# A change to a kernel

A Trainium2 kernel in raw Bass. Each change is traced through the code before it is run; then its result is given, and at the end why.

## The inputs

From the reference program:

~~~python
D_MODEL = 1024
BATCH = 1
SEQ = 128
DEPTH = 1
DEC_BATCH = 1
DEC_SEQ = 1024
PAST_LEN = 128
GRID_W = 64
H_A = 8
N_A = 64
D_A = H_A * N_A
H_B = 8
N_B = 64
D_B = H_B * N_B
LORA_W = 64
LORA_A = 64
LORA_G = 128
D_A_COLS = 3 * D_A + LORA_W + LORA_A + LORA_G
D_IN = D_A_COLS + 3 * D_B
WIN_R = 8
WIN_C = 16
N_EXPERTS = 16
EC_FACTOR = 2
D_EXPERT = 2816
RMS_EPS = 1e-6
GN_EPS = 64e-5
ATTN_SCALE = N_B ** -0.5
NEG_INF = -1e30
kernel_name = 'hybrid_rwkv7_natten_ec_diffusion_step'
_drawn_inputs = setup_inputs
def setup_inputs(seed: int = 0) -> dict:
    key = jax.random.key(seed)
    ks = jax.random.split(key, 40)
    nrm = lambda i, shape, s: jax.random.normal(ks[i], shape, jnp.float32) * s
    return {
        'x_prompt': nrm(0, (BATCH, SEQ, D_MODEL), 1.0),
        'x_sample': nrm(1, (DEC_BATCH, DEC_SEQ, D_MODEL), 1.0),
        'cache_na_k': nrm(2, (DEC_BATCH, DEPTH, PAST_LEN, H_B, N_B), 1.0),
        'cache_na_v': nrm(3, (DEC_BATCH, DEPTH, PAST_LEN, H_B, N_B), 1.0),
        'state_rwkv': nrm(4, (DEC_BATCH, DEPTH, 2, H_A, N_A, N_A), 0.5),
        'c': nrm(5, (DEC_BATCH, D_MODEL), 1.0),
        'c_ctx': nrm(6, (D_MODEL,), 1.0),
        'final_norm_g': 1.0 + nrm(7, (D_MODEL,), 0.05),
        'norm1_g': 1.0 + nrm(8, (DEPTH, D_MODEL), 0.05),
        'norm2_g': 1.0 + nrm(9, (DEPTH, D_MODEL), 0.05),
        'w_mod': nrm(10, (DEPTH, D_MODEL, 6 * D_MODEL), D_MODEL ** -0.5),
        'b_mod': nrm(11, (DEPTH, 6 * D_MODEL), 0.01),
        'w_in': nrm(12, (DEPTH, D_MODEL, D_IN), D_MODEL ** -0.5),
        'mu_prev': jax.random.uniform(ks[13], (DEPTH, D_A_COLS), jnp.float32, 0.0, 0.5),
        'mu_next': jax.random.uniform(ks[14], (DEPTH, D_A_COLS), jnp.float32, 0.0, 0.5),
        'w0': nrm(15, (DEPTH, 2, D_A), 0.5),
        'w_up': nrm(16, (DEPTH, 2, LORA_W, D_A), LORA_W ** -0.5),
        'a0': nrm(17, (DEPTH, 2, D_A), 0.5),
        'a_up': nrm(18, (DEPTH, 2, LORA_A, D_A), LORA_A ** -0.5),
        'g_up': nrm(19, (DEPTH, LORA_G, D_A), LORA_G ** -0.5),
        'k_k': 0.85 + nrm(20, (DEPTH, D_A), 0.05),
        'k_a': 1.0 + nrm(21, (DEPTH, D_A), 0.05),
        'r_k': nrm(22, (DEPTH, H_A, N_A), 0.1),
        'gn_g': 1.0 + nrm(23, (DEPTH, D_A), 0.05),
        'gn_b': nrm(24, (DEPTH, D_A), 0.01),
        'rpb': nrm(25, (DEPTH, H_B, 2 * WIN_R - 1, 2 * WIN_C - 1), 0.1),
        'w_out': nrm(26, (DEPTH, D_MODEL, D_MODEL), D_MODEL ** -0.5),
        'router': nrm(27, (DEPTH, D_MODEL, N_EXPERTS), D_MODEL ** -0.5),
        'e_gate': nrm(28, (DEPTH, N_EXPERTS, D_MODEL, D_EXPERT), D_MODEL ** -0.5),
        'e_up': nrm(29, (DEPTH, N_EXPERTS, D_MODEL, D_EXPERT), D_MODEL ** -0.5),
        'e_down': nrm(30, (DEPTH, N_EXPERTS, D_EXPERT, D_MODEL), D_EXPERT ** -0.5),
    }
def setup_inputs(seed=0):
    import zlib
    import numpy as np
    out = dict(_drawn_inputs(seed))
    spreads = {}
    factors = {'state_rwkv': 6.437, 'b_mod': 2.846, 'gn_g': 2.879, 'gn_b': 23.551, 'rpb': 3.77}
    for name, (base, spread) in spreads.items():
        noise = np.random.default_rng([zlib.crc32(name.encode()), seed]).standard_normal(out[name].shape)
        drawn = base * np.exp(spread * noise) if base else spread * noise
        out[name] = __import__('jax').numpy.asarray(drawn.astype(out[name].dtype))
    for name, factor in factors.items():
        out[name] = (out[name] * factor).astype(out[name].dtype)
    return out
~~~

## The kernel

This version passes the check below. Parts that the changes do not touch are left out, as marked.

~~~python
from contextlib import ExitStack
import concourse.bass as bass
from concourse import mybir
F32 = mybir.dt.float32
BF16 = mybir.dt.bfloat16
I32 = mybir.dt.int32
U32 = mybir.dt.uint32
ALU = mybir.AluOpType
ACT = mybir.ActivationFunctionType
AX = mybir.AxisListType
P = 128
D = 1024
KD = D // P
NS = 1024
NP = 128
NT = NS + NP
TILES = NT // P
HEADS = 8
HN = 64
DA = HEADS * HN
PAIRS = HEADS // 2
ACOLS = 3 * DA + 256
DIN = ACOLS + 3 * DA
GRID = 64
# ... lines 25 to 37 left out
PIECES = [(0, 512), (512, 512), (1024, 128)]
# ... lines 39 to 41 left out
class Chip:
# ... lines 43 to 45 left out
        self.bank = [ctx.enter_context(nc.psum_tensor(f"bank{i}", [P, 512], F32)) for i in range(8)]
    def sb(self, name, shape, dt=F32, ctx=None):
        return (ctx or self.ctx).enter_context(self.nc.sbuf_tensor(name, shape, dt))
    def sem(self, name):
        self.sems.append(self.nc.alloc_semaphore(name))
        return self.sems[-1]
    def hold(self, eng, sem, value):
        eng.wait_ge(sem, value)
        eng.sem_inc(self.passed, 1)
# ... lines 55 to 60 left out
    def __init__(self, eng, sem, chip=None):
        self.eng, self.sem, self.base, self.count, self.chip = eng, sem, 0, 0, chip
# ... lines 63 to 76 left out
    return bass.AP(tensor=ap.tensor, offset=row * P, ap=[[P, n], [1, P]])
def modulation(K, A):
    nc = K.nc
    CH = 512
    WB = 4
    NCH = 6 * D // CH
    ctx = ExitStack()
    with ctx:
# ... lines 85 to 87 left out
        sig = K.sb("cond_sig", [P, 16], ctx=ctx)
# ... lines 89 to 97 left out
        w_in = [K.sem(f"m_w_in{i}") for i in range(WB)]
# ... lines 99 to 109 left out
        with nc.Block() as block:
# ... lines 111 to 197 left out
            def _(act):
                act.wait_ge(vec_ok, 1)
                nc.scalar.activation(sig[:, :], K.vecT[:, V_C:V_C + 16], ACT.Sigmoid).then_inc(sig_ok, 1)
            @block.tensor
            def _(pe):
# ... lines 203 to 206 left out
                for c in range(NCH):
                    pe.wait_ge(w_in[c % WB], 16 * (c // WB + 1))
# ... lines 209 to 220 left out
def norm1(K, A):
    nc = K.nc
    ctx = ExitStack()
    with ctx:
# ... lines 225 to 229 left out
        sq_ok = K.sem("n1_sumsq")
# ... lines 231 to 237 left out
        with nc.Block() as block:
            @block.sync
            def _(sp):
                for i in range(TILES):
                    if i >= 3:
                        sp.wait_ge(xn_ok, i - 2)
                    src = A["x_sample"][0, i * P:(i + 1) * P, :] if i < 8 else A["x_prompt"][0, :, :]
                    sp.dma_start(xt[i % 3][:, :], src).then_inc(x_in[i % 3], 16)
            @block.scalar
            def _(act):
                def squares(i):
                    act.wait_ge(x_in[i % 3], 16 * (i // 3 + 1))
                    nc.scalar.activation(junk[:, :], xt[i % 3][:, :], ACT.Square,
                                         accum_out=ss[:, 0, i:i + 1]).then_inc(sq_ok, 1)
                    act.wait_ge(ms_ok, i + 1)
                    nc.scalar.activation(ss[:, 1, i:i + 1], ss[:, 2, i:i + 1], ACT.Sqrt).then_inc(rt_ok, 1)
                squares(0)
                for i in range(TILES):
# ... lines 256 to 259 left out
                    for k in range(4, 8):
                        last = nc.scalar.activation(K.hT[:, k, i * P:(i + 1) * P],
                                                    K.bank[4 + i % 4][:, (k - 4) * P:(k - 3) * P], ACT.Identity,
                                                    scale=K.s1[:, k, s:s + 1], bias=K.modT[:, SH1 * 8 + k, s:s + 1])
                    last.then_inc(a_ok, 1)
            @block.vector
            def _(dve):
                def normalise(i):
                    dve.wait_ge(sq_ok, i + 1)
                    nc.vector.tensor_scalar(ss[:, 2, i:i + 1], ss[:, 0, i:i + 1], 1.0 / D, EPS, ALU.mult,
                                            ALU.add).then_inc(ms_ok, 1)
                    dve.wait_ge(rt_ok, i + 1)
                    nc.vector.reciprocal(ss[:, 0, i:i + 1], ss[:, 1, i:i + 1]).then_inc(rc_ok, 1)
# ... lines 273 to 290 left out
            def _(pe):
                for i in range(TILES):
                    pe.wait_ge(xn_ok, i + 1)
                    if i >= 4:
                        pe.wait_ge(d_ok, i - 3)
                        pe.wait_ge(a_ok, i - 3)
                    for k in range(KD):
                        last = nc.tensor.transpose(K.bank[(0 if k < 4 else 4) + i % 4][:, (k % 4) * P:(k % 4 + 1) * P],
                                                   xn[i % 2][:, k * P:(k + 1) * P], K.ident[:, :])
                        if k % 4 == 3:
                            last.then_inc(t_ok, 1)
def rwkv(K, A):
    nc = K.nc
    ctx = ExitStack()
    PW = NT + 3
# ... lines 306 to 311 stand in the diff
            return K.sb("r_" + name, shape, dt, ctx=ctx)
        wblk = [sb(f"w{i}", [P, KD, P]) for i in range(2)]
        lora = sb("lora", [P, NT])
        sigg = sb("sigg", [P, NT])
        wup = [sb(f"wup{d}", [P, P]) for d in range(2)]
        gup = sb("gup", [P, P])
        pv = sb("pairvec", [P, 15])
        pc = sb("pairconst", [P, 4])
        lc = sb("loraconst", [P, 2])
        raw = sb("raw", [P, PW])
        r, k, v, kk, kds, t0, t1, sig, aa = (sb(n, [P, NT]) for n in
                                             ("r", "k", "v", "kk", "kds", "t0", "t1", "sig", "aa"))
        R, Q, B, KB = ([sb(f"{n}{d}", [P, NT]) for d in range(2)] for n in "RQBK")
# ... lines 325 to 335 left out
        S = [sb(f"S{d}", [P, P]) for d in range(2)]
        ST = [sb(f"ST{d}", [P, P]) for d in range(2)]
        bank = K.bank
        def sem(name):
            return K.sem("r_" + name)
        w_in = [sem(f"w_in{i}") for i in range(2)]
        up_in, st_in = sem("up_in"), sem("state_in")
        proj = sem("projected")
        rawd = sem("raw_copied")
# ... lines 345 to 357 stand in the diff
        mm, mm_ok, w0_ok = sem("M_psum"), sem("M_ok"), sem("W0_ok")
        xt, xt_ok, pps, p_ok = sem("XT_psum"), sem("XT_ok"), sem("PV_psum"), sem("PV_ok")
        ups, u_ok, ops, o_ok = sem("U_psum"), sem("U_ok"), sem("Y_psum"), sem("Y_ok")
# ... lines 361 to 367 stand in the diff
            return g if g == 8 or d == 0 else 7 - g
        with nc.Block() as block:
            @block.sync
            def _(sp):
# ... lines 372 to 382 stand in the diff
                        sp.dma_start(wup[d][HN:P, :], A["a_up"][0, d, :, bass.ds(p * P, P)]).then_inc(up_in, 16)
                    sp.dma_start(gup[:, :], A["g_up"][0, :, bass.ds(p * P, P)]).then_inc(up_in, 16)
                    for d in range(2):
                        for h in range(2):
# ... lines 387 to 392 stand in the diff
                            sp.dma_start(A["new_s"][0, 0, d, bass.ds(p * 2 + h, 1), :, :]
                                         .rearrange("a v k -> (a v) k"),
                                         ST[d][h * HN:(h + 1) * HN, h * HN:(h + 1) * HN]).then_inc(st_st, 16)
# ... lines 396 to 407 stand in the diff
                                                start=True, stop=True)
                    return last
# ... lines 410 to 445 stand in the diff
                            return p * (GR * per) + (g * per + i)
                        for d in range(2):
                            at = chunk_of(d, g) * P
                            for q, src in enumerate((Q[d], B[d], KB[d], v)):
# ... lines 450 to 452 left out
                        if g:
                            pe.wait_ge(o_ok, gv(2, 0))
# ... lines 455 to 537 left out
                            nc.tensor.matmul(bank[4 + d][:, 0:P], tok[d][:, 2, :], tok[d][:, 3, :],
                                             start=False, stop=True).then_inc(sps, 1)
                    pe.wait_ge(s_ok, p * NG + NG)
# ... lines 541 to 555 stand in the diff
                    for c, (at, m) in enumerate(PIECES):
                        dst = at + SAMPLE if at < NS else PROMPT
                        last = nc.scalar.activation(raw[:, dst:dst + m], bank[first + c][:, 0:m], ACT.Copy)
                    last.then_inc(rawd, 1)
                def full(out, first, func, **kw):
                    for c, (at, m) in enumerate(PIECES):
                        last = nc.scalar.activation(out[:, at:at + m], bank[first + c][:, 0:m], func, **kw)
# ... lines 563 to 568 stand in the diff
                act.wait_ge(shifted, 2)
                nc.scalar.activation(lora[0:HN, :], lora[0:HN, :], ACT.Tanh).then_inc(lora_ok, 1)
                act.wait_ge(proj, 2)
# ... lines 572 to 592 stand in the diff
                        nc.scalar.activation(B[d][:, :], t0[:, :], ACT.Exp, scale=DECAY)
# ... lines 594 to 599 stand in the diff
                        for d in range(2):
                            act.wait_ge(tr, gv(2, d + 1))
                            nc.scalar.activation(flat(tok[d][:, :, :]), bank[6 + d][:, :], ACT.Copy).then_inc(tr_ok, 1)
                        for lev in range(1, LV + 1):
                            for d in range(2):
                                act.wait_ge(tps, gv(2 * LV, 2 * (lev - 1) + d + 1))
                                dst = T[d] if lev == 1 else W[d]
                                nc.scalar.activation(flat(dst[:, :, :]), bank[4 + d][:, 0:2 * P],
                                                     ACT.Copy).then_inc(tt_ok, 1)
                        act.wait_ge(xt, gv(2, 2))
                        for d in range(2):
                            nc.scalar.activation(XT[d][:, :], bank[6][:, d * P:(d + 1) * P],
                                                 ACT.Copy).then_inc(xt_ok, 1)
                        for d in range(2):
                            act.wait_ge(ops, gv(2, d + 1))
# ... lines 615 to 626 stand in the diff
                V = nc.vector
                V.memset(raw[:, :], 0.0).then_inc(shifted, 1)
                V.memset(ST[0][:, :], 0.0)
                V.memset(ST[1][:, :], 0.0).then_inc(pair_ok, 1)
                link(V.tensor_tensor(lc[:, :], K.vecT[:, V_MUPL:V_MUPL + 2], K.vecT[:, V_MUNL:V_MUNL + 2], ALU.add))
                link(V.tensor_scalar(lc[:, :], lc[:, :], -1.0, 1.0, ALU.mult, ALU.add))
                def shift(out, c0, mp, mn):
                    for s, at, n in ((SAMPLE, 0, NS), (PROMPT, NS, NP)):
                        last = V.tensor_scalar(out[:, at:at + n], raw[:, s:s + n], c0, None, ALU.mult)
                    link(last)
                    for s, at, n in ((SAMPLE, 0, NS), (PROMPT, NS, NP)):
                        last = V.scalar_tensor_tensor(out[:, at:at + n], raw[:, s - 1:s - 1 + n], mp,
                                                      out[:, at:at + n], ALU.mult, ALU.add)
                    link(last)
                    for s, at, n in ((SAMPLE, 0, NS), (PROMPT, NS, NP)):
                        last = V.scalar_tensor_tensor(out[:, at:at + n], raw[:, s + 1:s + 1 + n], mn,
                                                      out[:, at:at + n], ALU.mult, ALU.add)
                    last.then_inc(shifted, 1)
                for i, out in enumerate((lora, sigg)):
                    dve.wait_ge(rawd, i + 1)
                    shift(out, lc[:, i:i + 1], K.vecT[:, V_MUPL + i:V_MUPL + i + 1],
# ... lines 648 to 650 left out
                with dve.Fori(0, PAIRS) as p:
                    link.enter(p, VL)
                    link(V.tensor_copy(pv[:, :], K.vecT[:, 0:60].rearrange("p (v q) -> p v q", q=PAIRS)
# ... lines 654 to 672 stand in the diff
                            link(V.tensor_tensor(t1[:, :], sig[:, :], t0[:, :], ALU.subtract))
                            link(V.tensor_tensor(wide(t1), wide(t1), tot(t0, P - 1).broadcast_to([P, TILES, P]), ALU.add))
                            cs, mi, to = t1, P // 2, 0
                        else:
                            cs, mi, to = t0, P // 2 - 1, P - 1
                        V.tensor_copy(mid[:, d, 0, :].unsqueeze(2), tot(cs, mi))
                        link(V.tensor_tensor(mid[:, d, 1, :].unsqueeze(2), tot(cs, to), tot(cs, mi), ALU.subtract))
                        if d == 0:
                            link(V.tensor_tensor(mid[:, d, 1, 0:7], mid[:, d, 1, 0:7], mid[:, d, 0, 1:8], ALU.add))
                        else:
                            link(V.tensor_tensor(mid[:, d, 1, 1:8], mid[:, d, 1, 1:8], mid[:, d, 0, 0:7], ALU.add))
# ... lines 684 to 702 stand in the diff
                        c = chunk_of(d, 0)
                        V.tensor_scalar(S[d][:, :], bank[6][:, d * P:(d + 1) * P], e1[:, d, c:c + 1], None,
                                        ALU.mult).then_inc(s_ok, 1)
                    for g in range(GR):
                        def gv(per, i, g=g):
                            return p * (GR * per) + (g * per + i)
# ... lines 709 to 713 left out
                        for d in range(2):
# ... lines 715 to 719 left out
                            V.tensor_tensor(W[d][:, :, :], W[d][:, :, :],
                                            K.ident[:, :].unsqueeze(1).broadcast_to([P, 2, P]), ALU.add).then_inc(w0_ok, 1)
# ... lines 722 to 739 left out
                        for d in range(2):
                            c = chunk_of(d, g)
                            dve.wait_ge(sps, gv(2, d + 1))
                            if g == GR - 2:
                                V.memset(S[d][:, :], 0.0).then_inc(s_ok, 1)
                                continue
                            V.tensor_scalar(S[d][:, :], S[d][:, :], e12[:, d, c:c + 1], None, ALU.mult)
# ... lines 747 to 773 stand in the diff
                    link.leave(PAIRS)
def attention(K, A):
# ... lines 776 to 789 left out
    with ctx:
        def sb(name, shape, dt=F32):
            return K.sb("t_" + name, shape, dt, ctx=ctx)
        def sem(name):
            return K.sem("t_" + name)
        wblk = [sb(f"w{i}", [P, KD, P]) for i in range(3)]
# ... lines 796 to 808 left out
        bank = K.bank
        w_in = [sem(f"w_in{i}") for i in range(3)]
        c_in = sem("cache_in")
        rp_in, sp_ok, tab_in, tab_ok, tab_base = sem("rpb_in"), sem("spread_ok"), sem("tab_in"), sem("tab_ok"), sem("prow_ok")
        proj, t_ps, t_ok = sem("proj"), sem("tok_psum"), sem("tok_ok")
# ... lines 814 to 818 left out
        o_ps, o_ok = sem("O_psum"), sem("O_ok")
        pair_ok = sem("pair_ok")
        w_in_v = A["w_in"].rearrange("l (k p) n -> p (l k) n", p=P)
# ... lines 822 to 827 left out
        with nc.Block() as block:
            @block.sync
            def _(sp):
# ... lines 831 to 837 left out
                with sp.Fori(0, PAIRS) as p:
                    sp.wait_ge(proj, p * 3 + 1)
                    for i in range(3):
                        sp.dma_start(wblk[i][:, :, :], w_in_v[:, :, bass.ds(p * P + (ACOLS + i * DA), P)])\
                          .then_inc(w_in[i], 16)
                    K.hold(sp, pair_ok, p + 1)
                    sp.dma_start(ckrow[:, :], A["cache_na_k"].rearrange("a b t h n -> (a b t) (h n)")
                                 [:, bass.ds(p * P, P)]).then_inc(c_in, 16)
                    sp.dma_start(cv[:, :], A["cache_na_v"].rearrange("a b t h n -> (a b t) (h n)")
                                 [:, bass.ds(p * P, P)]).then_inc(c_in, 16)
# ... lines 848 to 861 left out
            def _(pool):
                link = Link(pool, g_chain, K)
                pool.memset(prow[:, :], 0.0).then_inc(tab_base, 1)
                with pool.Fori(0, PAIRS) as p:
                    link.enter(p, 9)
                    K.hold(pool, tab_in, p * 64 + 64)
                    for half in range(2):
                        rows = slice(half * GRID, (half + 1) * GRID)
# ... lines 870 to 889 left out
            def _(pe):
                with pe.Fori(0, PAIRS) as p:
                    pe.wait_ge(pair_ok, p + 1)
                    for i in range(3):
# ... lines 894 to 896 left out
                        first = 0 if i != 1 else 3
# ... lines 898 to 970 left out
            def _(act):
                with act.Fori(0, PAIRS) as p:
# ... lines 973 to 992 left out
                    def normalised(i):
# ... lines 994 to 996 left out
                        nc.scalar.activation(pr[i % 3][:, 0:n], pr[i % 3][:, 0:n], ACT.Copy,
                                             scale=st[:, 2, i:i + 1]).then_inc(n_ok, 1)
# ... lines 999 to 1021 left out
            def _(dve):
# ... lines 1023 to 1027 left out
                with dve.Fori(0, PAIRS) as p:
# ... lines 1029 to 1069 left out
                    def reciprocal(i):
                        dve.wait_ge(e_ok, p * NU + (i + 1))
                        V.reciprocal(st[:, 2, i:i + 1], st[:, 1, i:i + 1]).then_inc(r_ok, 1)
# ... lines 1073 to 1088 left out
    return bass.AP(tensor=K.dram["mod_rows"].tensor, offset=(2 * KD * part + s) * P, ap=[[0, P], [2 * P, KD], [1, P]])
def output(K, A):
    nc = K.nc
    ctx = ExitStack()
    with ctx:
        def sb(name, shape, dt=F32):
            return K.sb("o_" + name, shape, dt, ctx=ctx)
        def sem(name):
            return K.sem("o_" + name)
# ... lines 1098 to 1107 left out
        bank = K.bank
        wo_in, row_in, x_in = [sem(f"wo_in{i}") for i in range(2)], sem("rows_in"), [sem(f"x_in{i}") for i in range(2)]
        v_chain, x2_ok, sq_ok, ms_ok, rt_ok, h2_ok = (sem(n) for n in ("dve_chain", "x2", "sumsq", "meansq", "root", "h2"))
        o_ps, h_ps, hta_ok, htv_ok, l_ps, max_ok, exp_ok, aff_ok, at_ps, at_ok = (
# ... lines 1112 to 1185 left out
            def _(act):
                for i in range(TILES):
                    act.wait_ge(x2_ok, i + 1)
                    nc.scalar.activation(junk[:, :], x2[:, i, :], ACT.Square, accum_out=st[:, 0, i:i + 1])\
                      .then_inc(sq_ok, 1)
                    act.wait_ge(ms_ok, i + 1)
                    nc.scalar.activation(st[:, 2, i:i + 1], st[:, 1, i:i + 1], ACT.Sqrt).then_inc(rt_ok, 1)
                    act.wait_ge(h_ps, i + 1)
                    nc.scalar.activation(h2T[:, 0:4, :].rearrange("p a b -> p (a b)"), bank[4][:, :], ACT.Copy)\
                      .then_inc(hta_ok, 1)
                    act.wait_ge(max_ok, i + 1)
                    nc.scalar.activation(aff[:, :], bank[6][:, 0:NE], ACT.Exp, bias=st[:, 3, i:i + 1],
                                         accum_out=st[:, 4, i:i + 1]).then_inc(exp_ok, 1)
                    act.wait_ge(at_ps, i + 1)
                    nc.scalar.activation(K.affT[:, i * P:(i + 1) * P], bank[7][0:NE, 0:P], ACT.Copy).then_inc(at_ok, 1)
# ... lines 1201 to 1267 left out
            def _(pe):
                pe.wait_ge(picked, 1)
                for j, src in enumerate((idxf, val)):
                    c = slice(j * NE, (j + 1) * NE)
                    nc.tensor.transpose(K.bank[0][:, c], src[:, 0:CAP], K.ident[0:NE, 0:NE])
                    last = nc.tensor.transpose(K.bank[1][0:CAPP, c], src[:, CAP:TOK], K.ident[0:NE, 0:NE])
                last.then_inc(turned, 1)
def experts(K, A):
    nc = K.nc
    ctx = ExitStack()
    DEPTH = 11
# ... lines 1279 to 1281 left out
    with ctx:
        def sb(name, shape, dt=F32):
            return K.sb("e_" + name, shape, dt, ctx=ctx)
        def sem(name):
            return K.sem("e_" + name)
# ... lines 1287 to 1299 left out
        bank = K.bank
        w_in = [sem(f"w_in{i}") for i in range(DEPTH)]
# ... lines 1302 to 1307 left out
        with nc.Block() as block:
            @block.sync
            def _(sp):
                gv = A["e_gate"].rearrange("l e (k p) f -> p (l e) k f", p=P)
                uv = A["e_up"].rearrange("l e (k p) f -> p (l e) k f", p=P)
                dv = A["e_down"].rearrange("l e (b p) n -> p (l e) b n", p=P)
                with sp.Fori(0, NE) as e:
                    for b in range(FB):
                        s = b % DEPTH
                        sp.wait_ge(used, e * FB + (b + 1))
                        sp.dma_start(wg[:, s, :, :], gv[:, bass.ds(e, 1), :, b * P:(b + 1) * P]
                                     .rearrange("p e k f -> p (e k) f")).then_inc(w_in[s], 16)
                        sp.dma_start(wu[:, s, :, :], uv[:, bass.ds(e, 1), :, b * P:(b + 1) * P]
                                     .rearrange("p e k f -> p (e k) f")).then_inc(w_in[s], 16)
                        sp.dma_start(wd[:, s, :], dv[:, bass.ds(e, 1), b, :].rearrange("p e n -> p (e n)"))\
                          .then_inc(w_in[s], 16)
# ... lines 1324 to 1423 left out
            def _(act):
# ... lines 1425 to 1437 left out
                def scaled(e):
                    act.wait_ge(free, e + 1)
                    act.wait_ge(i_ok, e + 2)
                    for j in range(2):
                        act.wait_ge(yp_ps, e * 2 + (j + 1))
                        nc.scalar.activation(yp[:, j * 512:(j + 1) * 512], bank[5][0:CAPP, :], ACT.Copy,
                                             scale=gcp[:, :]).then_inc(sa_ok, 1)
# ... lines 1445 to 1507 left out
def final(K, A):
    nc = K.nc
    ctx = ExitStack()
    with ctx:
        def sb(name, shape, dt=F32):
            return K.sb("f_" + name, shape, dt, ctx=ctx)
        def sem(name):
            return K.sem("f_" + name)
# ... lines 1516 to 1520 left out
        rows, f_in = sem("rows_in"), [sem(f"f_in{i}") for i in range(4)]
        chain, x_ok, sq_ok, ms_ok, rt_ok, y_ok = (sem(n) for n in ("chain", "x3", "sumsq", "meansq", "root", "y"))
# ... lines 1523 to 1525 left out
            def _(sp):
                for s in range(2):
                    sp.dma_start(gt2[:, s, :], mod_row(K, GT2, s)).then_inc(rows, 16)
                sp.dma_start(gf[:, :], bass.AP(tensor=A["final_norm_g"].tensor, offset=0, ap=[[0, P], [1, D]]))\
                  .then_inc(rows, 16)
                for i in range(TILES):
                    if i >= 4:
                        sp.wait_ge(y_st[i % 4], 16 * (i // 4))
                    src = K.dram["ffn"][i * P:(i + 1) * P, :] if i < 8 else K.dram["ffnp"][:, :]
                    sp.dma_start(f[i % 4][:, :], src).then_inc(f_in[i % 4], 16)
            @block.scalar
            def _(act):
                for i in range(TILES + 1):
                    if i < TILES:
                        act.wait_ge(x_ok, i + 1)
                        nc.scalar.activation(junk[:, :], K.x2[:, i, :], ACT.Square, accum_out=st[:, 0, i:i + 1])\
                          .then_inc(sq_ok, 1)
                        act.wait_ge(ms_ok, i + 1)
                        nc.scalar.activation(st[:, 2, i:i + 1], st[:, 1, i:i + 1], ACT.Sqrt).then_inc(rt_ok, 1)
                    if i:
                        t = i - 1
                        act.wait_ge(y_ok, t + 1)
                        dst = A["y_sample"][0, t * P:(t + 1) * P, :] if t < 8 else A["y_prompt"][0, :, :]
                        act.dma_start(dst, f[t % 4][:, :]).then_inc(y_st[t % 4], 16)
                for i in range(4):
                    act.wait_ge(y_st[i], 16 * len(range(i, TILES, 4)))
# ... lines 1552 to 1575 left out
        K = Chip(nc, ctx)
# ... lines 1577 to 1579 left out
        K.ident = K.sb("ident", [P, P])
        K.eps = K.sb("eps", [P, 3])
        K.zero = K.sb("zero", [P, D])
        K.vecT = K.sb("vecT", [P, V_ROWS])
        K.modT = K.sb("modT", [P, 16, 2])
        K.s1 = K.sb("s1", [P, KD, 2])
        K.affT = K.sb("affT", [NE, NT])
        K.idx = K.sb("idx", [P, NE + 1], U32)
        K.idxp = K.sb("idxp", [CAPP, NE + 1], U32)
        K.gate = K.sb("gate", [P, NE])
        K.gatep = K.sb("gatep", [CAPP, NE])
        big = K.sb("hT_x2", [P, KD * NT])
        K.hT = big[:, :].rearrange("p (k t) -> p k t", k=KD)
        K.x2 = big[:, :].rearrange("p (i n) -> p i n", i=TILES)
# ... lines 1594 to 1598 left out
                K.head_ones = K.sb("head_ones", [P, P], ctx=scan)
# ... lines 1600 to 1624 left out
def kernel(**inputs):
# ... lines 1626 to 1630 left out
    for name in _INS:
        a = np.ascontiguousarray(inputs[name])
        arrays["in_" + name] = a
        A[name] = nc.dram_tensor("in_" + name, a.shape, mybir.dt.from_np(a.dtype), kind="ExternalInput").ap()
    for name, shape in _OUTS:
        A[name] = nc.dram_tensor("out_" + name, shape, F32, kind="ExternalOutput").ap()
# ... lines 1637 to 1639 left out
~~~

## The check

Each version is built for the chip and then run in the instruction-level simulator with its race detector on. The run must end, and the outputs must be finite and agree with the reference within bounds. A version can fail by a data race, a semaphore race, a deadlock, NaN or inf, wrong values, a read of memory that it has not written, or a refusal by the build. The simulator fills memory that was never written with NaN and refuses most reads of bytes that still belong to an earlier tile. The race detector takes semaphore waits and drains, with what follows from them, as order. Queue order serves between TensorE's matmuls and transposes, except in the row-tile case below; on another engine it does not order a compute instruction's write after an earlier compute instruction's read, whatever the distance. It also counts as data races, when nothing orders them, two engines on one PSUM bank and 32-partition quadrant, reads included; two matmuls from different row tiles of one tiling mode into one bank and quadrant; and two Pool instructions in which different Q7 cores both read or both write the same 16 partitions, the cores being counted from each operand's start partition. A wait on an engine's compute instruction covers its earlier compute instructions. Most reads of SBUF or PSUM bytes last written under another tensor's name are refused, padding included.

## Change 1, to the kernel above

~~~diff
--- before.py
+++ after.py
@@ -306,6 +306,7 @@
     SAMPLE, PROMPT = 1, NS + 2
     LV = 6
     GR = TILES
+    ORDER = (1, 0, 2)
     BLK = 3 * PAIRS
     with ctx:
         def sb(name, shape, dt=F32):
@@ -345,13 +346,16 @@
         shifted = sem("shifted")
         lora_ok = sem("lora_ok")
         v_chain = sem("dve_chain")
-        sq_ok, norm_ps, norm_ok, norm_used = sem("ksq_ok"), sem("norm_psum"), sem("norm_ok"), sem("norm_used")
+        sq_ok, norm_ps, norm_ok, kk_ok = (sem(n) for n in ("ksq_ok", "norm_psum", "norm_ok", "kk_ok"))
+        bonus_ok, aa_used, aff_ok, kds_ok, rq_ok = (sem(n) for n in ("bonus_ok", "a_used", "kfactor_ok", "ksum_ok",
+                                                                     "RQ_ok"))
         gate_ps, gate_ok = sem("gate_psum"), sem("gate_ok")
         bonus_in, bonus_ps, y_sum = sem("bonus_in"), sem("bonus_psum"), sem("y_sum")
         mean_ps, centred, sqd = sem("mean_psum"), sem("centred"), sem("y_squared")
         var_ps, root_ok, prep_ok, pair_ok = sem("var_psum"), sem("root_ok"), sem("prep_ok"), sem("pair_ok")
+        pv_ok = sem("pairvec_ok")
         wg_ps, ag_ps, wg_ok, ag_ok = sem("wgate_psum"), sem("agate_psum"), sem("wgate_ok"), sem("agate_ok")
-        exps_in, exps_ok, gates_used = sem("exps_in"), sem("exps_ok"), sem("gates_used")
+        exps_in, exps_ok = sem("exps_in"), sem("exps_ok")
         st_t = sem("state_transposed")
         st_out, st_st = sem("state_out"), sem("state_stored")
         tr, tr_ok = sem("tokmajor_psum"), sem("tokmajor_ok")
@@ -361,7 +365,7 @@
         sps, s_ok = sem("S_psum"), sem("S_ok")
         tps, tt_ok = sem("T_psum"), sem("T_copied")
         xps, x_ok, yps, y_ok = sem("X_psum"), sem("X_ok"), sem("TX_psum"), sem("TX_ok")
-        VL = 76
+        VL = 66
         w_in_v = A["w_in"].rearrange("l (k p) n -> p (l k) n", p=P)
         NG = 2 * (GR + 1)
         def chunk_of(d, g):
@@ -372,11 +376,11 @@
                 for i in range(2):
                     c = (BLK + i) * P
                     sp.dma_start(wblk[i][:, :, :], w_in_v[:, :, c:c + P]).then_inc(w_in[i], 16)
+                sp.wait_ge(proj, 1)
+                sp.dma_start(wblk[0][:, :, :], w_in_v[:, :, DA:DA + P]).then_inc(w_in[0], 16)
                 with sp.Fori(0, PAIRS) as p:
-                    for i in range(3):
-                        sp.wait_ge(proj, p * 3 + (3 if i == 2 else 2))
-                        sp.dma_start(wblk[i % 2][:, :, :],
-                                     w_in_v[:, :, bass.ds(p * P + i * DA, P)]).then_inc(w_in[i % 2], 16)
+                    sp.wait_ge(proj, p * 3 + 2)
+                    sp.dma_start(wblk[1][:, :, :], w_in_v[:, :, bass.ds(p * P, P)]).then_inc(w_in[1], 16)
                     sp.wait_ge(pair_ok, p + 1)
                     for d in range(2):
                         sp.dma_start(wup[d][0:HN, :], A["w_up"][0, d, :, bass.ds(p * P, P)]).then_inc(up_in, 16)
@@ -387,6 +391,10 @@
                             sp.dma_start(ST[d][h * HN:(h + 1) * HN, h * HN:(h + 1) * HN],
                                          A["state_rwkv"][0, 0, d, bass.ds(p * 2 + h, 1), :, :]
                                          .rearrange("a v k -> (a v) k")).then_inc(st_in, 16)
+                    sp.wait_ge(proj, p * 3 + 3)
+                    sp.dma_start(wblk[0][:, :, :], w_in_v[:, :, bass.ds(p * P + 2 * DA, P)]).then_inc(w_in[0], 16)
+                    sp.wait_ge(proj, p * 3 + 5)
+                    sp.dma_start(wblk[0][:, :, :], w_in_v[:, :, bass.ds(p * P + (DA + P), P)]).then_inc(w_in[0], 16)
                     sp.wait_ge(st_out, p * 2 + 2)
                     for d in range(2):
                         for h in range(2):
@@ -396,12 +404,19 @@
                     K.hold(sp, st_st, p * 64 + 64)
             @block.tensor
             def _(pe):
-                def project(buf, first):
-                    for c, (at, n) in enumerate(PIECES):
-                        for kc in range(KD):
+                def project(buf, first, pieces=range(3), chunks=range(KD)):
+                    for c in pieces:
+                        at, n = PIECES[c]
+                        for kc in chunks:
                             last = nc.tensor.matmul(bank[first + c][:, 0:n], wblk[buf][:, kc, :],
                                                     K.hT[:, kc, at:at + n], start=(kc == 0), stop=(kc == KD - 1))
-                    last.then_inc(proj, 1)
+                    if 2 in pieces:
+                        last.then_inc(proj, 1)
+                def gates(d, rows):
+                    for b, col, (at, n) in ((6, 0, PIECES[0]), (7, 0, PIECES[1]), (5, 2 * P, PIECES[2])):
+                        last = nc.tensor.matmul(bank[b][:, col:col + n], wup[d][rows, :], lora[rows, at:at + n],
+                                                start=True, stop=True)
+                    return last
                 def full(lhsT, rhs, first):
                     for c, (at, n) in enumerate(PIECES):
                         last = nc.tensor.matmul(bank[first + c][:, 0:n], lhsT, rhs[:, at:at + n],
@@ -410,36 +425,43 @@
                 for i in range(2):
                     pe.wait_ge(w_in[i], 16)
                     project(i, 3 * i)
+                pe.wait_ge(w_in[0], 32)
+                pe.wait_ge(rawd, 2)
+                project(0, 3, pieces=[0])
+                pe.wait_ge(lora_ok, 2)
                 with pe.Fori(0, PAIRS) as p:
-                    pe.wait_ge(pair_ok, p + 1)
-                    pe.wait_ge(rawd, p * 3 + 2)
-                    pe.wait_ge(w_in[0], p * 32 + 32)
-                    project(0, 0)
+                    pe.wait_ge(up_in, p * 80 + 80)
+                    pe.wait_ge(root_ok, p + 1)
+                    gates(0, slice(0, HN)).then_inc(wg_ps, 1)
+                    project(0, 3, pieces=[1])
+                    pe.wait_ge(wg_ok, p * 2 + 1)
+                    project(0, 3, pieces=[2])
                     pe.wait_ge(w_in[1], p * 16 + 32)
-                    project(1, 3)
+                    project(1, 0, pieces=[0])
                     pe.wait_ge(rawd, p * 3 + 3)
+                    gates(0, slice(HN, P)).then_inc(ag_ps, 1)
+                    project(1, 0, pieces=[1, 2])
+                    pe.wait_ge(sq_ok, p + 1)
+                    pe.wait_ge(ag_ok, p * 2 + 1)
+                    full(K.head_ones[:, :], t0, 3).then_inc(norm_ps, 1)
+                    pe.wait_ge(norm_ok, p + 1)
+                    gates(1, slice(0, HN)).then_inc(wg_ps, 1)
+                    pe.wait_ge(rawd, p * 3 + 4)
                     pe.wait_ge(w_in[0], p * 32 + 48)
-                    project(0, 0)
-                    pe.wait_ge(rawd, p * 3 + 4)
-                    pe.wait_ge(sq_ok, p + 1)
-                    full(K.head_ones[:, :], t0, 3).then_inc(norm_ps, 1)
-                    pe.wait_ge(lora_ok, 2)
-                    pe.wait_ge(up_in, p * 80 + 80)
-                    pe.wait_ge(rawd, p * 3 + 5)
-                    for d in range(2):
-                        if d:
-                            pe.wait_ge(wg_ok, p * 2 + 1)
-                        full(wup[d][0:HN, :], lora[0:HN, :], 0).then_inc(wg_ps, 1)
-                        if d:
-                            pe.wait_ge(ag_ok, p * 2 + 1)
-                        else:
-                            pe.wait_ge(norm_ok, p + 1)
-                        full(wup[d][HN:P, :], lora[HN:P, :], 3).then_inc(ag_ps, 1)
+                    project(0, 0, pieces=[0])
+                    pe.wait_ge(wg_ok, p * 2 + 2)
+                    gates(1, slice(HN, P)).then_inc(ag_ps, 1)
+                    project(0, 0, pieces=[1, 2])
+                    pe.wait_ge(ag_ok, p * 2 + 2)
+                    full(gup[:, :], sigg, 3).then_inc(gate_ps, 1)
                     pe.wait_ge(st_in, p * 64 + 64)
                     for d in range(2):
                         last = nc.tensor.transpose(bank[6][:, d * P:(d + 1) * P], ST[d][:, :], K.ident[:, :])
                     last.then_inc(st_t, 1)
                     pe.wait_ge(prep_ok, p + 1)
+                    pe.wait_ge(rq_ok, p * 2 + 2)
+                    pe.wait_ge(rawd, p * 3 + 5)
+                    pe.wait_ge(gate_ok, p + 1)
                     pe.wait_ge(s_ok, p * NG + 2)
                     for g in range(GR):
                         def gv(per, i, g=g):
@@ -541,15 +563,17 @@
                     for d in range(2):
                         last = nc.tensor.transpose(bank[6][:, d * P:(d + 1) * P], S[d][:, :], K.ident[:, :])
                     last.then_inc(st_t, 1)
-                    pe.wait_ge(o_ok, p * (2 * GR) + 2 * GR)
-                    full(gup[:, :], sigg, 0).then_inc(gate_ps, 1)
                     pe.wait_ge(bonus_in, p + 1)
                     full(K.head_ones[:, :], aa, 3).then_inc(bonus_ps, 1)
+                    pe.wait_ge(o_ok, p * (2 * GR) + 2 * GR)
                     pe.wait_ge(y_sum, p + 1)
-                    pe.wait_ge(gate_ok, p + 1)
                     full(K.head_ones[:, :], t0, 0).then_inc(mean_ps, 1)
+                    pe.wait_ge(bonus_ok, p + 1)
+                    pe.wait_ge(w_in[0], p * 32 + 64)
+                    project(0, 3, pieces=[0], chunks=range(0, 4))
                     pe.wait_ge(sqd, p + 1)
-                    full(K.head_ones[:, :], t1, 3).then_inc(var_ps, 1)
+                    full(K.head_ones[:, :], t1, 0).then_inc(var_ps, 1)
+                    project(0, 3, pieces=[0], chunks=range(4, KD))
             @block.scalar
             def _(act):
                 def copy_raw(first):
@@ -563,6 +587,7 @@
                     return last
                 def flat(ap):
                     return ap.rearrange("p a b -> p (a b)")
+                act.sem_inc(root_ok, 1)
                 act.wait_ge(shifted, 1)
                 act.wait_ge(proj, 1)
                 copy_raw(0)
@@ -572,21 +597,16 @@
                 copy_raw(3)
                 act.wait_ge(shifted, 3)
                 nc.scalar.activation(sigg[:, :], sigg[:, :], ACT.Sigmoid).then_inc(lora_ok, 1)
+                def gates(out, **kw):
+                    for b, col, (at, n) in ((6, 0, PIECES[0]), (7, 0, PIECES[1]), (5, 2 * P, PIECES[2])):
+                        last = nc.scalar.activation(out[:, at:at + n], bank[b][:, col:col + n], ACT.Sigmoid, **kw)
+                    return last
                 with act.Fori(0, PAIRS) as p:
-                    for i in range(3):
+                    def block_raw(i):
                         act.wait_ge(proj, p * 3 + (3 + i))
                         act.wait_ge(shifted, p * 3 + (3 + i))
-                        copy_raw(3 if i == 1 else 0)
-                    act.wait_ge(norm_ps, p + 1)
-                    full(sig, 3, ACT.Sqrt, bias=K.eps[:, 1:2]).then_inc(norm_ok, 1)
-                    act.wait_ge(norm_used, p + 1)
-                    for d in range(2):
-                        if d:
-                            act.wait_ge(gates_used, p * 2 + 1)
-                        act.wait_ge(wg_ps, p * 2 + (d + 1))
-                        full(sig, 0, ACT.Sigmoid, bias=pv[:, 6 + d:7 + d]).then_inc(wg_ok, 1)
-                        act.wait_ge(ag_ps, p * 2 + (d + 1))
-                        full(aa, 3, ACT.Sigmoid, bias=pv[:, 8 + d:9 + d]).then_inc(ag_ok, 1)
+                        copy_raw(0 if i else 3)
+                    def decays(d):
                         act.wait_ge(exps_in, p * 2 + (d + 1))
                         nc.scalar.activation(R[d][:, :], t0[:, :], ACT.Exp, scale=-DECAY)
                         nc.scalar.activation(Q[d][:, :], t1[:, :], ACT.Exp, scale=-DECAY)
@@ -594,6 +614,33 @@
                         nc.scalar.activation(e1[:, d, :], mid[:, d, 0, :], ACT.Exp, scale=-DECAY)
                         nc.scalar.activation(e12[:, d, :], mid[:, d, 1, :], ACT.Exp,
                                              scale=-DECAY).then_inc(exps_ok, 1)
+                    act.wait_ge(pair_ok, p + 1)
+                    act.wait_ge(pv_ok, p + 1)
+                    act.wait_ge(wg_ps, p * 2 + 1)
+                    gates(sig, bias=pv[:, 6:7]).then_inc(wg_ok, 1)
+                    block_raw(0)
+                    act.wait_ge(ag_ps, p * 2 + 1)
+                    gates(aa, bias=pv[:, 8:9]).then_inc(ag_ok, 1)
+                    decays(0)
+                    act.wait_ge(ag_ok, p * 2 + 1)
+                    nc.scalar.activation(kds[:, :], aa[:, :], ACT.Identity, scale=pv[:, 11:12],
+                                         bias=pc[:, 3:4]).then_inc(aff_ok, 1)
+                    block_raw(1)
+                    act.wait_ge(norm_ps, p + 1)
+                    full(t1, 3, ACT.Sqrt, bias=K.eps[:, 1:2]).then_inc(norm_ok, 1)
+                    act.wait_ge(wg_ps, p * 2 + 2)
+                    gates(sig, bias=pv[:, 7:8]).then_inc(wg_ok, 1)
+                    act.wait_ge(aa_used, p * 2 + 1)
+                    act.wait_ge(ag_ps, p * 2 + 2)
+                    act.wait_ge(aff_ok, p * 2 + 1)
+                    gates(aa, bias=pv[:, 9:10]).then_inc(ag_ok, 1)
+                    decays(1)
+                    block_raw(2)
+                    act.wait_ge(aa_used, p * 2 + 2)
+                    nc.scalar.activation(aa[:, :], aa[:, :], ACT.Identity, scale=pv[:, 11:12],
+                                         bias=pc[:, 3:4]).then_inc(aff_ok, 1)
+                    act.wait_ge(gate_ps, p + 1)
+                    full(sig, 3, ACT.Copy).then_inc(gate_ok, 1)
                     for g in range(GR):
                         def gv(per, i, g=g):
                             return p * (GR * per) + (g * per + i)
@@ -615,12 +662,21 @@
                             at = chunk_of(d, g) * P
                             nc.scalar.activation((t0, t1)[d][:, at:at + P], bank[2 + d][:, 0:P],
                                                  ACT.Copy).then_inc(o_ok, 1)
-                    act.wait_ge(gate_ps, p + 1)
-                    full(sig, 0, ACT.Copy).then_inc(gate_ok, 1)
                     act.wait_ge(centred, p + 1)
                     nc.scalar.activation(t1[:, :], t0[:, :], ACT.Square).then_inc(sqd, 1)
                     act.wait_ge(var_ps, p + 1)
-                    full(kk, 3, ACT.Sqrt, bias=K.eps[:, 2:3], scale=1.0 / HN).then_inc(root_ok, 1)
+                    full(t1, 0, ACT.Sqrt, bias=K.eps[:, 2:3], scale=1.0 / HN).then_inc(root_ok, 1)
+            @block.gpsimd
+            def _(pool):
+                with pool.Fori(0, PAIRS) as p:
+                    for d in range(2):
+                        K.hold(pool, exps_ok, p * 2 + (d + 1))
+                        K.hold(pool, shifted, p * 3 + 5)
+                        K.hold(pool, kk_ok, p + 1)
+                        nc.gpsimd.tensor_tensor(Q[d][:, :], Q[d][:, :], kk[:, :], ALU.mult)
+                        nc.gpsimd.tensor_tensor(R[d][:, :], R[d][:, :], r[:, :], ALU.mult).then_inc(rq_ok, 1)
+                    K.hold(pool, aff_ok, p * 2 + 2)
+                    nc.gpsimd.tensor_tensor(kds[:, :], kds[:, :], aa[:, :], ALU.add).then_inc(kds_ok, 1)
             @block.vector
             def _(dve):
                 link = Link(dve, v_chain)
@@ -654,19 +710,13 @@
                                        [:, :, bass.ds(p, 1)].rearrange("p v q -> p (v q)")))
                     link(V.tensor_tensor(pc[:, 0:3], pv[:, 0:3], pv[:, 3:6], ALU.add))
                     link(V.tensor_scalar(pc[:, 0:3], pc[:, 0:3], -1.0, 1.0, ALU.mult, ALU.add))
-                    link(V.tensor_scalar(pc[:, 3:4], pv[:, 11:12], -1.0, 1.0, ALU.mult, ALU.add))
-                    for i, out in enumerate((r, k, v)):
+                    V.tensor_scalar(pc[:, 3:4], pv[:, 11:12], -1.0, 1.0, ALU.mult, ALU.add).then_inc(pv_ok, 1)
+                    def block(i, out):
+                        j = ORDER[i]
                         dve.wait_ge(rawd, p * 3 + (3 + i))
-                        shift(out, pc[:, i:i + 1], pv[:, i:i + 1], pv[:, 3 + i:4 + i])
+                        shift(out, pc[:, j:j + 1], pv[:, j:j + 1], pv[:, 3 + j:4 + j])
                         dve.wait_ge(shifted, p * 3 + (4 + i))
-                        if i == 1:
-                            link(V.tensor_scalar(kk[:, :], k[:, :], pv[:, 10:11], None, ALU.mult))
-                            V.tensor_tensor(t0[:, :], kk[:, :], kk[:, :], ALU.mult).then_inc(sq_ok, 1)
-                    dve.wait_ge(norm_ok, p + 1)
-                    V.reciprocal(t1[:, :], sig[:, :]).then_inc(norm_used, 1)
-                    dve.wait_ge(norm_used, p + 1)
-                    link(V.tensor_tensor(kk[:, :], kk[:, :], t1[:, :], ALU.mult))
-                    for d in range(2):
+                    def cumulated(d):
                         dve.wait_ge(wg_ok, p * 2 + (d + 1))
                         link(V.tensor_tensor_scan(t0[:, :], K.scan_keep[:, :], sig[:, :], 0.0, ALU.mult, ALU.add))
                         if d:
@@ -684,19 +734,33 @@
                         link(V.tensor_tensor(wide(t0), wide(cs), mid[:, d, 0, :].unsqueeze(2).broadcast_to([P, TILES, P]),
                                              ALU.subtract))
                         V.tensor_tensor(t1[:, :], t0[:, :], sig[:, :], ALU.subtract).then_inc(exps_in, 1)
+                    def products(d):
                         dve.wait_ge(exps_ok, p * 2 + (d + 1))
+                        dve.wait_ge(ag_ok, p * 2 + (d + 1))
                         link(V.tensor_tensor(KB[d][:, :], B[d][:, :], k[:, :], ALU.mult))
-                        link(V.tensor_tensor(B[d][:, :], B[d][:, :], kk[:, :], ALU.mult))
-                        link(V.tensor_tensor(B[d][:, :], B[d][:, :], aa[:, :], ALU.mult))
-                        link(V.tensor_tensor(R[d][:, :], R[d][:, :], r[:, :], ALU.mult))
-                        link(V.tensor_tensor(Q[d][:, :], Q[d][:, :], kk[:, :], ALU.mult))
-                        link(V.tensor_scalar(aa[:, :], aa[:, :], pv[:, 11:12], pc[:, 3:4], ALU.mult, ALU.add))
-                        link(V.tensor_tensor(KB[d][:, :], KB[d][:, :], aa[:, :], ALU.mult))
-                        if d == 0:
-                            V.tensor_copy(kds[:, :], aa[:, :]).then_inc(gates_used, 1)
-                        else:
-                            V.tensor_tensor(kds[:, :], kds[:, :], aa[:, :], ALU.add).then_inc(gates_used, 1)
-                        dve.wait_ge(gates_used, p * 2 + (d + 1))
+                        V.tensor_tensor(B[d][:, :], B[d][:, :], aa[:, :], ALU.mult).then_inc(aa_used, 1)
+                        dve.wait_ge(aa_used, p * 2 + (d + 1))
+                    dve.wait_ge(pair_ok, p + 1)
+                    cumulated(0)
+                    block(0, k)
+                    link(V.tensor_scalar(kk[:, :], k[:, :], pv[:, 10:11], None, ALU.mult))
+                    dve.wait_ge(exps_ok, p * 2 + 1)
+                    V.tensor_tensor(t0[:, :], kk[:, :], kk[:, :], ALU.mult).then_inc(sq_ok, 1)
+                    products(0)
+                    dve.wait_ge(aff_ok, p * 2 + 1)
+                    link(V.tensor_tensor(KB[0][:, :], KB[0][:, :], kds[:, :], ALU.mult))
+                    dve.wait_ge(norm_ok, p + 1)
+                    link(V.reciprocal(t1[:, :], t1[:, :]))
+                    V.tensor_tensor(kk[:, :], kk[:, :], t1[:, :], ALU.mult).then_inc(kk_ok, 1)
+                    dve.wait_ge(kk_ok, p + 1)
+                    block(1, r)
+                    link(V.tensor_tensor(B[0][:, :], B[0][:, :], kk[:, :], ALU.mult))
+                    cumulated(1)
+                    block(2, v)
+                    products(1)
+                    link(V.tensor_tensor(B[1][:, :], B[1][:, :], kk[:, :], ALU.mult))
+                    dve.wait_ge(aff_ok, p * 2 + 2)
+                    link(V.tensor_tensor(KB[1][:, :], KB[1][:, :], aa[:, :], ALU.mult))
                     V.memset(pc[:, 0:1], 0.0).then_inc(prep_ok, 1)
                     dve.wait_ge(st_t, p * 2 + 1)
                     for d in range(2):
@@ -747,27 +811,32 @@
                             link(V.scalar_tensor_tensor(ST[d][:, :], bank[4 + d][:, 0:P], e12[:, d, c:c + 1],
                                                         K.head_mask[:, :], ALU.mult, ALU.mult))
                             V.tensor_tensor(S[d][:, :], S[d][:, :], ST[d][:, :], ALU.add).then_inc(s_ok, 1)
+                        if g == 0:
+                            dve.wait_ge(kds_ok, p + 1)
+                            link(V.tensor_tensor(kds[:, :], kds[:, :], k[:, :], ALU.mult))
+                        elif g == 1:
+                            V.scalar_tensor_tensor(aa[:, :], r[:, :], pv[:, 12:13], kds[:, :], ALU.mult,
+                                                   ALU.mult).then_inc(bonus_in, 1)
                     dve.wait_ge(st_t, p * 2 + 2)
                     for d in range(2):
                         V.tensor_copy(ST[d][:, :], bank[6][:, d * P:(d + 1) * P]).then_inc(st_out, 1)
-                    link(V.tensor_tensor(kds[:, :], kds[:, :], k[:, :], ALU.mult))
-                    V.scalar_tensor_tensor(aa[:, :], r[:, :], pv[:, 12:13], kds[:, :], ALU.mult,
-                                           ALU.mult).then_inc(bonus_in, 1)
+                    dve.wait_ge(o_ok, p * (2 * GR) + 2 * GR)
+                    V.tensor_tensor(t0[:, :], t0[:, :], t1[:, :], ALU.add).then_inc(y_sum, 1)
                     dve.wait_ge(bonus_ps, p + 1)
                     for c, (at, n) in enumerate(PIECES):
                         last = V.tensor_tensor(kds[:, at:at + n], v[:, at:at + n], bank[3 + c][:, 0:n], ALU.mult)
-                    link(last)
-                    dve.wait_ge(o_ok, p * (2 * GR) + 2 * GR)
-                    V.tensor_tensor(t0[:, :], t0[:, :], t1[:, :], ALU.add).then_inc(y_sum, 1)
+                    last.then_inc(bonus_ok, 1)
+                    dve.wait_ge(y_sum, p + 1)
                     dve.wait_ge(mean_ps, p + 1)
                     for c, (at, n) in enumerate(PIECES):
                         last = V.scalar_tensor_tensor(t0[:, at:at + n], bank[c][:, 0:n], -1.0 / HN, t0[:, at:at + n],
                                                       ALU.mult, ALU.add)
                     last.then_inc(centred, 1)
-                    dve.wait_ge(root_ok, p + 1)
-                    link(V.reciprocal(t1[:, :], kk[:, :]))
+                    dve.wait_ge(root_ok, p + 2)
+                    link(V.reciprocal(t1[:, :], t1[:, :]))
                     link(V.tensor_tensor(t0[:, :], t0[:, :], t1[:, :], ALU.mult))
                     link(V.tensor_scalar(t0[:, :], t0[:, :], pv[:, 13:14], pv[:, 14:15], ALU.mult, ALU.add))
+                    dve.wait_ge(bonus_ok, p + 1)
                     link(V.tensor_tensor(t0[:, :], t0[:, :], kds[:, :], ALU.add))
                     V.tensor_tensor(K.yA[:, bass.ds(p, 1), :].rearrange("p a t -> p (a t)"), t0[:, :], sig[:, :],
                                     ALU.mult).then_inc(pair_ok, 1)
~~~

### Trace

1. Hunks in order.
   - `ORDER = (1, 0, 2)` is added. Seven semaphores are added (`kk_ok`, `bonus_ok`, `aa_used`, `aff_ok`, `kds_ok`, `rq_ok`, `pv_ok`), and `norm_used` and `gates_used` go. `VL` goes from 76 to 66.
   - SP: the weight loads for `wblk[0]` and `wblk[1]` are reordered, with k of the next pair prefetched.
   - PE: `project` takes pieces and chunks. `gates` uses banks 6, 7 and bank 5 columns 256:384. The gate matmul moves before the scan.
   - PE tail: bonus goes to banks 3-5, then the `o_ok` wait, mean to 0-2, half of the k projection to bank 3, var to 0-2.
   - ACT: `root_ok` is primed, the order changes, and the affine goes to `kds` and `aa`. The norm root and the variance root go to `t1`.
   - Pool: new block on `Q`, `R`, `kds`.
   - DVE: reordered preparation, bonus product inside the scan at g = 0 and 1, new tail.

2. SP and projection counts.
   - `proj`: the prelude gives 1 and 2, and the piece-0-only call adds nothing. The pair gives 3p+3, 3p+4, 3p+5.
   - `w_in[0]`: 16, 32, then 48+32p and 64+32p. `w_in[1]`: 16, then 32+16p. The PE waits for 48+32p, 64+32p and 32+16p match.
   - Overwrites: r loads at `proj` 3p+2, v at 3p+3 after k was consumed, next k at 3p+5 after v. At p=3 the prefetch column is DA+4·128=1024, inside the matrix. Closed.

3. Does `VL = 66` agree?
   - Removed links: `pc[:, 3:4]` one; the `kk` multiply one; seven per direction, 14; `link(last)` after the bonus one. That is 17.
   - Added: `V.reciprocal` one; `KB` in `products` two; `KB[0]` with `kds`, `B[0]`, `B[1]`, `KB[1]` four. That is 7.
   - The other printed links keep their number, with `kds` times `k` only moved. 76-17+7=66. It agrees.

4. PSUM in the preparation, p=0 then p=1.
   - `gates(0, slice(0, HN))` writes 6, 7 and 5 after `root_ok` p+1. At p=0 the primed increment gives 1, and `rawd` 2 had freed 3-5. At p=1 the variance root stands behind `centred`, which stands behind the DVE copies out of bank 6.
   - Piece 1 goes to bank 4 while ACT reads 6, 7 and 5. Piece 2 goes to bank 5 only after `wg_ok` 2p+1.
   - The second gate group waits for `rawd` 3p+3, so ACT has left bank 5. The norm matmul waits for `ag_ok` 2p+1, and `gates(1, ...)` for `norm_ok`. The v projection waits for `rawd` 3p+4, the gate matmul for `ag_ok` 2p+2. The bank discipline holds here.

5. Shared SBUF in the preparation.
   - `t0`: ACT reads it in `decays(0)`. DVE overwrites it with the square after `wait_ge(exps_ok, p * 2 + 1)`. PE reads it before `norm_ps`, and DVE rewrites it after `norm_ok`.
   - `t1`: ACT's own earlier read is ordered before its root write by `exps_ok`, `sq_ok`, `norm_ps`.
   - `sig`: the second write follows `exps_in` 2p+1, and the gate copy follows `exps_in` 2p+2.
   - `aa`: the second write waits for `aa_used` 2p+1 and `aff_ok` 2p+1. The in-place affine waits for `aa_used` 2p+2, which DVE raised after `ag_ok` 2p+2.
   - `pv` is rewritten after DVE has passed `aff_ok` 2p+2 of the earlier pair, so ACT's reads are over.

6. Pool. Are its operands legal and ordered? All are SBUF fp32 starting at partition 0, so each Q7 core keeps its own 16 partitions. `Q` waits for `exps_ok` and `kk_ok`, `R` for `shifted` 3p+5, which is r. `kds` waits for `aff_ok` 2p+2, raised after `aa_used` 2p+2, which stands after DVE's read of `kds` for `KB[0]`. PE waits for `rq_ok` 2p+2, and DVE for `kds_ok` before its multiply. `kk` is not rewritten until the next pair. Closed by these waits.

7. Is there a cycle? Take p=0: pair_ok and pv_ok, wg_ps 1, wg_ok 1, proj 3, rawd 3, ag_ps 1, ag_ok 1. DVE's `exps_in` 1 needs only wg_ok 1. sq_ok 1 leads to norm_ps, norm_ok, wg_ps 2, wg_ok 2, ag_ps 2. Then come exps_in 2, rawd 5, aa_used 2, aff_ok 2, gate_ok 1 and prep_ok 1. Each wait has an earlier producer. No cycle shows.

8. The scan's end, where waits moved. ACT's last printed part of each g is
   `act.wait_ge(ops, gv(2, d + 1))` and a copy from `bank[2 + d][:, 0:P]` with `.then_inc(o_ok, 1)`.
   For d=1 that reads bank 3. GR is 9, so at g=8, p=0 this copy brings `o_ok` to 18.
   - PE at the head of a trip has `if g: pe.wait_ge(o_ok, gv(2, 0))`. At g=8 the value is 16, so only trips 0 to 7 are covered.
   - After the loop PE has `pe.wait_ge(s_ok, p * NG + NG)`, the transposes into bank 6, then `pe.wait_ge(bonus_in, p + 1)` and `full(K.head_ones[:, :], aa, 3)`. Piece 0 writes bank 3, all 128 partitions, columns 0 to 511.
   - Only after this stands `pe.wait_ge(o_ok, p * (2 * GR) + 2 * GR)`, the wait for 18.

9. Does another wait cover the copy at g=8?
   - `s_ok` is raised by DVE after `dve.wait_ge(sps, gv(2, d + 1))`, that is, after PE's state matmuls. The printed update reads `S`, `e12`, banks 4 and 5, `K.head_mask` and `ST`, nothing that ACT's Y copy produces.
   - `bonus_in` is now raised at g=1, seven trips earlier, so it adds nothing. Before the change it followed the scan, and PE had also passed the `o_ok` wait before writing banks 3-5.
   - `gate_ok` now precedes the scan.
   - DVE's own `o_ok` wait comes after `st_out`, and PE's bonus write does not wait for it.
   - The left-out PE and DVE scan lines are not seen. The head-of-trip wait for the previous trip and the two full-count waits after the scan are what the print shows.
   So ACT's read of bank 3 at g=8 and PE's write of bank 3 have no path between them. The Trainium skill's PSUM page says a TensorE write beside another engine's read of one bank and quadrant is a collision that the hardware does not arbitrate, and that it must be guarded by a semaphore. Its columns 0:128 even share bytes.

10. Remaining tail. Mean goes to banks 0-2 after `o_ok` and `y_sum`. The k half goes to bank 3 after `bonus_ok`, var to 0-2 after `sqd`, which follows DVE's reads. DVE waits `root_ok` p+2, matching the primed count. `t1` is read by the var matmul before ACT's root overwrites it. The second chunk half continues bank 3 with no new start in between. `K.yA` and `pair_ok` close the pair.

11. Weighing. Counts, values and progress hold on the printed lines. One access stands out: the bonus matmul into bank 3 ahead of the final `o_ok` wait, unordered against ACT's last Y copy at p=0, g=8, d=1. The detector works by order rather than by timing, so it should be reported in the first pair. Only an unseen wait in the scan could close it. The forecast is a data race on PSUM.

Verdict before the run: it fails with a data race (chance of passing: 10 in 100).

### Result

The version failed with a data race.

~~~text
PsumBankConflict: PSUM bank conflict (core 0): PE WRITE(bank3) and the earlier Activation READ(bank3) both use PSUM bank 3, partitions 0-31, and nothing orders them: the earlier instruction is Activation instruction #264 and engine PE is only synchronized with Activation instructions through #262.
Prior Instruction I-3653 : ACT Activation wait:S[r_Y_psum]>=R[Activation_tmp_3595] out=[dt.float32@r_t1_set+1024:[[1152, 128], [1, 128]]] in=[dt.float32@bank3_set:[[512, 128], [1, 128]], 0, 1, 0] func=ActivationFunctionType.Copy  update:S[r_Y_ok]++1
Current Instruction I-2961 :  PE Matmult wait:S[r_bonus_in]>=R[PE_tmp_929] out=[dt.float32@bank3_set:[[512, 128], [1, 512]]] in=[dt.float32@r_aa_set:[[1152, 128], [1, 512]], dt.float32@head_ones_set:[[128, 128], [1, 128]]] start_tensor_calc=True stop_tensor_calc=True tile_size=(128, 128) tile_position=(0, 0) 
~~~

## Trying a fix

Steps 8 and 9 found this fault. The message's PE write is piece 0 of the bonus matmul; the Activation read, #264, is the last Y copy, since r_t1 offset 1024 is chunk 8 at d=1. The full-count `o_ok` wait must precede that matmul.

~~~diff
--- before.py
+++ after.py
@@ -564,7 +564,7 @@
                         last = nc.tensor.transpose(bank[6][:, d * P:(d + 1) * P], S[d][:, :], K.ident[:, :])
                     last.then_inc(st_t, 1)
+                    pe.wait_ge(o_ok, p * (2 * GR) + 2 * GR)
                     pe.wait_ge(bonus_in, p + 1)
                     full(K.head_ones[:, :], aa, 3).then_inc(bonus_ps, 1)
-                    pe.wait_ge(o_ok, p * (2 * GR) + 2 * GR)
                     pe.wait_ge(y_sum, p + 1)
                     full(K.head_ones[:, :], t0, 0).then_inc(mean_ps, 1)
~~~

At p=0 the wait for 18 covers both Y copies of g=8 before bank 3 is written, and it still covers the mean matmul. ACT reaches 18 from PE work already issued, so no cycle arises, and no count changes. Banks 4 and 5 rest on `s_ok` as before. The remaining risk is a second fault, hidden so far, in the tail or in the prefetch across pairs; the printed waits there look complete. Chance of passing: 87 in 100.

The patched version passed the check.

The patched version passed, so the full-count wait before the bonus matmul supplies the missing order; it was not run on a chip. It cures the fault: both Y copies of g = 8 now finish before bank 3 is written. It gives up the overlap of the bonus matmul with those copies and keeps the rest of the change. Pieces 1 and 2, which go to banks 4 and 5, are held back too; of the three pieces only piece 0 writes a bank that those copies read.

## Why change 1 failed

The rule that decides the case is on the Trainium skill's PSUM page: a TensorE write beside another engine's access to one bank and quadrant must be ordered by a semaphore. On a chip an overlap raises `PSUM_COLLISION` and can return wrong data; how often the two overlap there was not run. Before the change PE passed the full `o_ok` wait ahead of the gate matmul, and the bonus matmul stood behind both.

The trace in hindsight. The forecast was right. Steps 8 and 9 decided it, and both hold: neither `s_ok` nor `bonus_in` covers ACT's last Y copy.

Recounted: `VL` is 76 - 17 + 7 = 66; at p=0 the last `o_ok` count is 18 and the head wait at g = 8 is 16; `bonus_in` comes seven trips before the last.

Step 9 left open an unseen wait in the omitted scan lines. The result settles that doubt, since the detector found no path. The clearances in steps 2 to 7 and 10 are supported by the patched version's pass, as far as the simulator goes. No second fault showed.

To carry over. When a producer's signal is moved earlier into a loop, or a matmul that stood behind a full-count wait is moved away, check that each later PSUM write is still ordered, directly or through other waits, after other engines' accesses to that bank and quadrant in the last trip, since a head-of-trip wait for the previous trip covers only the earlier trips.
